# A change to a kernel

A Trainium2 kernel in raw Bass. Each change is traced through the code before it is run; then its result is given, and at the end why.

## The inputs

From the reference program:

~~~python
D_MODEL = 1024
BATCH = 1
SEQ = 1024
DEPTH = 1
DEC_BATCH = 8
DEC_SEQ = 1
PAST_LEN = 4096
PAGE_SIZE = 128
ATTN_WIDTH = D_MODEL // 2
POOL_WIDTH = D_MODEL - ATTN_WIDTH
N_HEADS = 8
HEAD_DIM = ATTN_WIDTH // N_HEADS
POOL_WINDOWS = (2, 4, 8, 16)
N_POOL_GROUPS = len(POOL_WINDOWS)
POOL_GROUP_DIM = POOL_WIDTH // N_POOL_GROUPS
POOL_STATE_LEN = max(POOL_WINDOWS) - 1
D_FF = -(-8 * D_MODEL // 768) * 256
IN_COLS = 3 * ATTN_WIDTH + N_HEADS + POOL_WIDTH
QBLOCK = 128
DEEPNORM_ALPHA = (2.0 * DEPTH) ** 0.25
DEEPNORM_BETA = (8.0 * DEPTH) ** -0.25
LN_EPS = 1e-5
NEG_INF = -1e30
kernel_name = "hymba_fox_poolformer_deepnorm_step"
~~~

The reference program's inputs, by name, type and shape:

~~~text
x_prompt: float32 [1, 1024, 1024]
x_sample: float32 [8, 1, 1024]
cache_k: float32 [1, 320, 128, 8, 64]
cache_v: float32 [1, 320, 128, 8, 64]
cache_logf: float32 [1, 320, 128, 8]
state_pool: float32 [1, 8, 15, 512]
page_table: int32 [8, 32]
w_in: float32 [1, 1024, 2056]
b_f: float32 [1, 8]
w_pool: float32 [1, 4, 128, 128]
pool_scale: float32 [1, 512]
w_o: float32 [1, 1024, 1024]
ln1_g: float32 [1, 1024]
ln1_b: float32 [1, 1024]
w_gate: float32 [1, 1024, 2816]
w_up: float32 [1, 1024, 2816]
w_down: float32 [1, 2816, 1024]
ln2_g: float32 [1, 1024]
ln2_b: float32 [1, 1024]
~~~

## The kernel

This version passes the check below. Parts that the changes do not touch are left out, as marked.

~~~python
from contextlib import ExitStack
import numpy as np
import concourse.bass as bass
from concourse import mybir
F32 = mybir.dt.float32
F32R = mybir.dt.float32r
I32 = mybir.dt.int32
U32 = mybir.dt.uint32
ALU = mybir.AluOpType
ACT = mybir.ActivationFunctionType
AX = mybir.AxisListType
P = 128
D = 1024
KC = D // P
ROWS = 1024
RT = ROWS // P
NB = 8
H = 8
HD = 64
AW = H * HD
PAIRS = H // 2
STEPS = 2 * RT
GROUPS = 4
# ... lines 24 to 42 left out
WS = 3
# ... lines 44 to 49 left out
TILES = list(range(3 * PAIRS)) + [3 * PAIRS + g for g in reversed(range(GROUPS))]
CATORDER = (0, 1, 2, 7, 6, 5, 3, 4)
SLOTS = PAIRS * STEPS
def product_steps():
    share = [RT + 4 - s % RT for s in range(STEPS) for _ in range(2)]
    chunks, last = {}, {}
    for p in range(PAIRS):
        positions = range(3 * p + 3, 3 * p + 6) if p + 1 < PAIRS else range(3 * PAIRS, NWT)
        steps = [(n, m, k) for n in positions for m in range(3) for k in range(KC)]
        at = 0
        for c in range(2 * STEPS):
            to = len(steps) * sum(share[:c + 1]) // sum(share)
            chunks[p, c] = steps[at:to]
            for n, m, k in steps[at:to]:
                last[n] = STEPS * p + c // 2
            at = to
    return chunks, last
CHUNKS, LASTSLOT = product_steps()
ENTRY = {n + WS: x for n, x in LASTSLOT.items() if n + WS < NWT}
# ... lines 69 to 89 left out
OINDEX = {ic: n for n, ic in enumerate(OUTPUT)}
# ... lines 91 to 108 left out
def sample_steps():
# ... lines 110 to 114 left out
    units = {step: TSTART + SPAN_S * n // (len(order) - 1) + 3 * (n >= parts("GU", 0)) for n, step in enumerate(order)}
# ... lines 116 to 125 left out
TINDEX = {step: n for n, step in enumerate(STREAM)}
# ... lines 127 to 142 left out
WTILE = {(kind, f): e for e, (kind, f, _) in enumerate(WORDER)}
class Chain:
    def __init__(self, eng, sem):
        self.eng, self.sem, self.n = eng, sem, 0
# ... lines 147 to 150 left out
def numbered(names):
    return {name: n for n, name in enumerate(names)}
def build(nc, t):
    ctx = ExitStack()
    with ctx:
        def sb(name, shape, dt=F32):
            return ctx.enter_context(nc.sbuf_tensor(name, shape, dt))
        def sem(name):
            return ctx.enter_context(nc.semaphore(name))
        XH = sb("XH", [P, KC, XW], F32R)
        XL = sb("XL", [P, KC, XW], F32R)
        WR = sb("WR", [P, WS, D])
        WH = sb("WH", [P, WS, D], F32R)
        WL = sb("WL", [P, WS, D], F32R)
        R2 = sb("R2", [P, 6, D], F32R)
        ACC = sb("ACC", [P, RT, D])
# ... lines 167 to 170 left out
        blkmask = sb("blkmask_sb", [P, H])
        gumask = sb("gumask_sb", [P, 2 * NB])
        QB = sb("QB", [P, AW])
        SC = sb("SC", [P, NPAGE, H])
        PR = sb("PR", [P, NPAGE, H])
# ... lines 176 to 179 left out
        wfH = sb("wfH", [P, KC, H], F32R)
        wfL = sb("wfL", [P, KC, H], F32R)
        bfc = sb("bfc", [H, 1])
        psc = sb("psc", [P, GROUPS])
        ones = sb("ones", [P, P])
# ... lines 185 to 213 left out
        def tile_slot(n):
            return (n + 2) % WS
        def output_bank(n):
            return PSM[:, n % 4, 0:OCW]
        def output_weights(m):
            if m == 2:
                lo = [WH[:, 2, :], WL[:, 2, :]]
                hi = [R2[:, 4, :], R2[:, 5, :]]
            else:
                part = (WH, WL) if m in (0, 3) else (R2, R2)
                at = 2 * (m in (1, 4))
                hi = [part[0][:, r, :] for r in range(2)]
                lo = [part[1][:, at + r, :] for r in range(2)]
# ... lines 227 to 229 left out
        def raw_weight(e):
            return (e + 2) % WS
        def weight_slot(kind, f):
            if kind == "D":
                return (WH[:, 2, :], WL[:, 2, :]) if f % 2 == 0 else (R2[:, 4, :], R2[:, 5, :])
            n = "GU".index(kind)
            return WH[:, n, :], WL[:, n, :]
# ... lines 237 to 243 left out
        xs_raw, wf_raw = sc[:, 2 * KC * NB:3 * KC * NB], sc[:, 3 * KC * NB:]
# ... lines 245 to 250 left out
        VST = AR[:, 8 * D:9 * D]
        KN = AR[:, 9 * D:10 * D]
        VN = [ACC[:, 5, :], AR[:, 7 * D:8 * D]]
        QX = ACC[:, 6, :]
        KX = [ACC[:, 7, :], ACC[:, 4, :]]
# ... lines 256 to 260 left out
        scanmask = VN[1]
        cum = PR[:].rearrange("p t h -> p (t h)")[:, 0:P]
        SST = sc[:, 0:NWT * NB].rearrange("p (j b) -> p j b", b=NB)
        KE_SLOTS = [ACC[:, 2, :], ACC[:, 3, :], WR[:, 2, :], WR[:, 1, :]]
        EARLY_SCORES = [PR[:], PDN[:].rearrange("p a q n -> p (a q n)").rearrange("p (t h) -> p t h", h=H)]
        WIN_AT = (8 * D + 8, 9 * D + 16)
        SN = AR[0:NB, 2 * D:2 * D + NWT * P]
        UN = WR[0:STATE, 2, AW:D]
        PROD = WR[32:32 + NB, 2, AW:D]
        XR = AR[:, 4 * D:8 * D].rearrange("p (i n) -> p i n", i=HRT)
        WP = QB[:].rearrange("p (g n) -> p g n", g=GROUPS)
        STT = WR[0:NB * STATE, 2, 0:AW]
# ... lines 273 to 280 left out
        def raw_product(n, m):
            kind, p = n % 3, n // 3
            dst = ACC[:, TILES[n] - 3 * PAIRS + GROUPS, :] if n >= 3 * PAIRS else (QX, KX[p % 2], VST)[kind]
            return dst[:, m * TH:min((m + 1) * TH, ROWS)]
# ... lines 285 to 293 left out
        LG2, LB2 = WR[:, 0, :], WR[:, 1, :]
# ... lines 295 to 313 left out
        U = numbered(order + [("w", 0)])
# ... lines 315 to 319 left out
        def raw_slot(e):
            return e % WS if e < KC + 2 * WS else 0
        def raw_count(e):
            return 16 * sum(raw_slot(n) == raw_slot(e) for n in range(e + 1))
        def x_entered(k):
            return 1 if k == 0 else k + 2
        xswf_ld, small_ld, raw_ld = sem("xswf_ld"), sem("small_ld"), [sem(f"raw_ld{n}") for n in range(WS)]
        consts, cons_hi = sem("consts"), sem("cons_hi")
        small_hi, small_lo = sem("small_hi"), sem("small_lo")
        ent_hi, ent_lo = sem("ent_hi"), sem("ent_lo")
        s_full, s_free, pt_full, pt_free, o_full, o_free = (
            sem(n) for n in ("s_full", "s_free", "pt_full", "pt_free", "o_full", "o_free"))
        tb_full, tb_free = sem("tb_full"), sem("tb_free")
        ob_full, ob_free = sem("ob_full"), sem("ob_free")
        dve_chain, pool_chain = sem("dve_chain"), sem("pool_chain")
# ... lines 335 to 341 stand in the diff
        mix_ld, stt_ld, sn_st = sem("mix_ld"), sem("stt_ld"), sem("sn_st")
        sd_done, lnew_done = sem("sd_done"), sem("lnew_done")
        cat_hi, cat_lo = sem("cat_hi"), sem("cat_lo")
        wo_ld, wo_hi, wo_lo = sem("wo_ld"), sem("wo_hi"), sem("wo_lo")
        x_ld, ln1_ld, qb_ld, gb_ld, vs_ld, vs_zero = (sem(n) for n in ("x_ld", "ln1_ld", "qb_ld", "gb_ld", "vs_ld", "vs_zero"))
        n1_var, n1_sd, n1_rs, n1_b, x1_hi, n1_alpha = (sem("n1_" + n) for n in ("var", "sd", "rs", "b", "hi", "alpha"))
        xr_ld = sem("xr_ld")
        ffn_ld = [sem(f"ffn_ld{n}") for n in range(WS)]
        ffn_hi, ffn_lo = sem("ffn_hi"), sem("ffn_lo")
        g_full, u_full, d_full, d_free = sem("g_full"), sem("u_full"), sem("d_full"), sem("d_free")
        silu_done, gu_done, hh_done, hl_done = sem("silu_done"), sem("gu_done"), sem("hh_done"), sem("hl_done")
        k_ld = [sem(f"k_ld{n}") for n in range(KS)]
# ... lines 354 to 364 left out
        e_ld, e_cs, e_gs, e_g1, e_sum, e_var, e_sd, e_rs, e_x1, e_t, e_xt, e_vec_ld = (
            sem("e_" + n) for n in ("ld", "cs", "gs", "g1", "sum", "var", "sd", "rs", "x1", "t", "xt", "vec_ld"))
        e_silu, e_hid, e_y, e_st = (sem("e_" + n) for n in ("silu", "hid", "y", "st"))
        block = ctx.enter_context(nc.Block())
        @block.sync
        def _(sp):
            def pages(n, ring, slot, cache, done, used=None, count=None):
                many = CH if ring is VR else KP
                numbers = [sp.value_load(page[0:1, bass.ds(n * many + j, 1)], min_val=0, max_val=POOL_PAGES - 1)
                           for j in range(many)]
                if used is not None:
                    sp.wait_ge(used, count)
# ... lines 377 to 384 stand in the diff
                    sp.wait_ge(ent_lo, before + 1)
                if e == 1 or e > KC:
                    src = t["w_in"][TILES[0 if e == 1 else e - KC]]
                else:
                    src = t["xT"][:, max(0, e - 1), :]
# ... lines 390 to 398 stand in the diff
            def query_weights(p):
                if p == 0:
                    sp.wait_ge(ent_lo, KC + WS + 1)
                elif p == 1:
                    sp.wait_ge(ent_lo, KC + 2 * WS)
                elif p == 2:
                    sp.wait_ge(qw_used, 1)
                else:
                    sp.wait_ge(ob_full, O["q", 0] + 1)
                sp.dma_start(KE_SLOTS[2 + p % 2], t["w_in"][3 * p]).then_inc(qw_ld[p % 2], 16)
            def early_keys(n):
                if n >= KE:
# ... lines 411 to 420 left out
            for e in range(WS, KC + 2 * WS):
                entry(e)
# ... lines 423 to 426 left out
            entry(KC + 2 * WS)
            query_weights(1)
            sp.wait_ge(cons_hi, 2)
            for dst, src in ((RC, t["rcnt"]), (SEL, t["sel"])):
                sp.dma_start(dst, src).then_inc(mix_ld, 16)
            query_weights(2)
            query_weights(3)
            for x, p, s in slots():
                if x == 6:
                    sp.wait_ge(tb_full, T["g", 1] + 1)
# ... lines 437 to 445 left out
                for n in range(2 * WS + 1, NWT):
                    if ENTRY[n - 1] + 2 == x:
                        entry(KC + n)
# ... lines 449 to 465 left out
            def output_load_raw(m):
                if m >= 1:
                    sp.wait_ge(wo_lo, m)
                sp.dma_start(WR[:, 0:2, :].rearrange("p a n -> p (a n)"), t["w_o4"][OCHUNK[m]]).then_inc(wo_ld, 16)
# ... lines 470 to 474 left out
            def weight_tile(e):
                kind, f, _ = WORDER[e]
                if e >= WS:
                    sp.wait_ge(ffn_lo, e - WS + 1)
                sp.dma_start(WR[:, raw_weight(e), :], weight_source(kind, f)).then_inc(ffn_ld[raw_weight(e)], 16)
            sp.wait_ge(ent_lo, KC + NWT)
# ... lines 481 to 485 left out
            for i in range(HRT):
                if i == 2:
                    sp.wait_ge(tb_full, T["ct", PAIRS - 1] + 1)
# ... lines 489 to 533 left out
            for u in range(LAST):
                b, o = divmod(u, WIN)
                for e in range(WS, len(WORDER)):
                    if WORDER[e - WS][2] + 3 == u:
# ... lines 538 to 588 left out
                else:
                    sp.wait_ge(n2_last, 1)
                sp.dma_start(t["y_p"][i * P:(i + 1) * P, :], ACC[:, i, :]).then_inc(y_st, 16)
            sp.wait_ge(y_st, 16 * RT)
            sp.wait_ge(e_st, 16)
            sp.wait_ge(misc_st, 16 * 4)
            sp.wait_ge(sn_st, 16 * 3)
            sp.wait_ge(kn_st, 16 * PAIRS)
            sp.wait_ge(vn_st, 16 * PAIRS)
        @block.gpsimd
        def _(pool):
            link = Chain(pool, pool_chain)
# ... lines 601 to 608 stand in the diff
                                        ).then_inc(logf_ld, 16)
            pool.dma_start(t["p_s"][:, 0:STATE - 1, :], t["state3"][:, 1:STATE, :]).then_inc(misc_st, 16)
            pool.wait_ge(f_done, 2)
            pool.dma_start(negF_d, fnf[:, 0:ROWS]).then_inc(negF_st, 16)
            pool.wait_ge(ob_free, O["ft"] + 1)
            pool.dma_start(t["f_p"].rearrange("(i p) h -> p i h", p=P), f_rows).then_inc(misc_st, 16)
            pool.dma_start(t["f_s"], f_new[:]).then_inc(misc_st, 16)
            def multiply(n):
                b, c = divmod(n, NKP)
                if n < EARLY:
                    pool.wait_ge(ke_ld[n % KE], 16 * KP * (n // KE + 1))
                    keys = KE_SLOTS[n % KE]
# ... lines 621 to 629 left out
            def entry_rest(n):
                e = KC + n
                pool.wait_ge(ent_hi, e + 1)
                pool.wait_ge(ent_lo, e)
                hi, lo = WH[:, tile_slot(n), :], WL[:, tile_slot(n), :]
                pool.tensor_tensor(lo, WR[:, raw_slot(e), :], hi.bitcast(F32), ALU.subtract).then_inc(ent_lo, 1)
            for x, p, s in slots():
# ... lines 637 to 644 left out
                for n in range(2 * WS, NWT):
# ... lines 646 to 652 left out
            for at in WIN_AT:
                pool.memset(AR[:, at - 8:at], 0.0).then_inc(pads, 1)
            pool.wait_ge(pads, 2)
            for g in reversed(range(GROUPS)):
                n = NWT - 1 - g
                pool.wait_ge(pt_free, 3 * n + 3)
                if g + 1 < GROUPS:
                    pool.wait_ge(s_full, U["w", g + 1] + 1)
                u = ACC[:, GROUPS + g, :]
                pool.tensor_copy(UT[:, g, 0:STATE], u[:, ROWS - STATE:]).then_inc(u_tail, 1)
                at = WIN_AT[0]
                link(pool.tensor_copy(AR[:, at:at + 1], u[:, 0:1]))
                ins = pool.tensor_tensor(AR[:, at + 1:at + ROWS], u[:, 1:], u[:, 0:ROWS - 1], ALU.add)
                for n in range(1, g + 1):
                    link(ins)
                    src, dst = WIN_AT[(n + 1) % 2], WIN_AT[n % 2]
                    ins = pool.tensor_tensor(AR[:, dst:dst + ROWS], AR[:, src:src + ROWS],
                                             AR[:, src - 2 ** n:src + ROWS - 2 ** n], ALU.add)
# ... lines 671 to 675 left out
            for c, dst in ((1, t["k_s"]), (2, t["v_s"])):
                pool.dma_start(dst.rearrange("b (p n) -> b p n", p=PAIRS), qkv[:, c]).then_inc(sn_st, 16)
            pool.dma_start(t["p_s"][:, STATE - 1, :], SN[:, 3 * PAIRS * P:]).then_inc(sn_st, 16)
            def rest(e):
# ... lines 680 to 682 left out
                pool.tensor_tensor(lo, WR[:, raw_weight(e), :], hi.bitcast(F32), ALU.subtract).then_inc(ffn_lo, 1)
# ... lines 684 to 702 left out
        def _(act):
            def entry_hi(e):
                act.wait_ge(raw_ld[raw_slot(e)], raw_count(e))
                if e == 1 or e > KC:
                    n = 0 if e == 1 else e - KC
                    if n >= WS:
                        act.wait_ge(pt_full, 3 * (n - WS) + 3)
                    dst = WH[:, tile_slot(n), :]
                else:
                    dst = XH[:, max(0, e - 1), 0:ROWS]
                act.copy(dst, WR[:, raw_slot(e), :]).then_inc(ent_hi, 1)
            def keep(n, m):
                act.wait_ge(pt_full, 3 * n + m + 1)
                if n == 0:
                    act.wait_ge(small_lo, 2)
                elif 3 <= n < 3 * PAIRS:
# ... lines 719 to 721 left out
                    elif kind == 2:
                        act.wait_ge(tb_full, T["vn", p - 1] + 1)
                    elif p >= 2:
                        act.wait_ge(conv_lo, 6 * (p - 2) + 6)
                        act.wait_ge(tb_full, T["kn", p - 2] + 1)
                elif n >= 3 * PAIRS:
                    g = TILES[n] - 3 * PAIRS
                    if g == 0:
                        act.wait_ge(tb_full, T["kn", PAIRS - 1] + 1)
# ... lines 731 to 739 left out
            def query_hi(p, hh):
                a = slice(64 * hh, 64 * hh + 64)
                act.wait_ge(pt_free, 9 * p + 3)
                if p >= 1:
                    act.wait_ge(s_full, U["s", STEPS * (p - 1) + RT * hh + RT - 1] + 1)
                act.copy(R2[a, 3 * hh, :], QX[a, :]).then_inc(conv_hi, 1)
            def key_hi(p, hh, n):
                a, b = slice(64 * hh, 64 * hh + 64), slice(64 - 64 * hh, 128 - 64 * hh)
                act.wait_ge(pt_free, 9 * p + 6)
                if p >= 1:
                    act.wait_ge(s_full, U["s", STEPS * (p - 1) + RT * hh + RT - 1] + 1)
                act.copy(R2[(a, b)[n], 3 * hh + 1, :], KX[p % 2][a, :]).then_inc(conv_hi, 1)
            def store_rows(kind, p):
                act.wait_ge(tb_free, T[kind, p] + 1)
                src, dst, stored = (KN, t["k_p"], kn_st) if kind == "kn" else (VN[p % 2], t["v_p"], vn_st)
                act.dma_start(dst[:, p * P:(p + 1) * P].rearrange("(i q) n -> q i n", q=P),
                              src.rearrange("q (i n) -> q i n", i=RT)).then_inc(stored, 16)
            def key_rows(p):
                act.wait_ge(tb_full, T["kn", p] + 1)
# ... lines 759 to 762 left out
            def keep_pair(p):
                act.wait_ge(tb_full, T["ct", p] + 1)
# ... lines 765 to 769 left out
            def output_hi(m):
# ... lines 771 to 773 left out
                elif m < 3:
                    act.wait_ge(pt_full, 3 * NWT)
                    act.wait_ge(s_full, U["s", SLOTS - 1] + 1)
                else:
                    act.wait_ge(o_full, OINDEX[(HRT - 1, 0) if m == 3 else (RT - 1, 1)] + 1)
                hi = (WH[:, 0:2, :], R2[:, 0:2, :], R2[:, 4:6, :], WH[:, 0:2, :], R2[:, 0:2, :])[m]
                act.copy(hi, WR[:, 0:2, :]).then_inc(wo_hi, 1)
            def cat_rows_hi(half, k):
                act.wait_ge(pt_full, 3 * NWT)
                if k < PAIRS:
                    act.wait_ge(tb_free, T["ct", k] + 1)
                else:
                    act.wait_ge(s_free, U["w", k - GROUPS] + 1)
                hc = slice(half * HALF, (half + 1) * HALF)
                act.copy(XH[:, k, hc], ACC[:, k, hc]).then_inc(cat_hi, 1)
# ... lines 789 to 797 stand in the diff
                keep(0, m)
            act.wait_ge(f_z, 1)
            act.activation(fb, fa, ACT.Exp, scale=-1.0).then_inc(f_t, 1)
            query_hi(0, 0)
            act.wait_ge(f_u, 1)
            act.activation(fa, fnf, ACT.Ln).then_inc(f_l, 1)
            for m in range(3):
                keep(1, m)
            key_hi(0, 0, 0)
            key_hi(0, 0, 1)
            query_hi(0, 1)
            key_hi(0, 1, 0)
            key_hi(0, 1, 1)
            entry_hi(KC + WS)
# ... lines 812 to 814 left out
            entry_hi(KC + WS + 1)
            entry_hi(KC + WS + 2)
            for x, p, s in slots():
# ... lines 818 to 834 left out
                if 0 <= v < SLOTS and v % 2:
                    w = (v % RT + 1) * P
                    act.wait_ge(tb_full, T["t", v] + 1)
# ... lines 838 to 853 left out
                for n in range(2 * WS, NWT):
                    if ENTRY[n] == x:
                        entry_hi(KC + n)
# ... lines 857 to 867 left out
            def tile_hi(e):
                kind, f, _ = WORDER[e]
                act.wait_ge(ffn_ld[raw_weight(e)], 16 * (e // WS + 1))
# ... lines 871 to 880 left out
                act.copy(weight_slot(kind, f)[0], WR[:, raw_weight(e), :]).then_inc(ffn_hi, 1)
# ... lines 882 to 884 left out
            def rows_hi(v):
                act.wait_ge(tb_full, T["x1", v] + 1)
# ... lines 887 to 983 left out
        def _(pe):
# ... lines 985 to 996 left out
            PARTS = ((0, 0), (0, 1), (1, 0))
            def product_step(n, m, k):
                w, x = (WH, WL), (XH, XL)
                if k == 0:
                    pe.wait_ge(ent_lo, entered(n))
                    if n >= 1:
                        pe.wait_ge(pt_free, 3 * n + m - 2)
                for a, b in PARTS:
                    ins = pe.matmul(third(n, m), w[a][:, tile_slot(n), k * P:(k + 1) * P], x[b][:, k, m * TH:(m + 1) * TH],
                                    start=(k == 0 and (a, b) == PARTS[0]), stop=(k == KC - 1 and (a, b) == PARTS[-1]))
                if k == KC - 1:
                    ins.then_inc(pt_full, 1)
            def product(n):
                for m in range(3):
                    for k in range(KC):
                        product_step(n, m, k)
            def turn(src, n=RT):
                for i in range(n):
                    ins = pe.transpose(TB[:, i * P:(i + 1) * P], src(i), ident[:])
# ... lines 1016 to 1034 stand in the diff
                pe.transpose(ob[:, i * H:(i + 1) * H], fz[:, i * P:(i + 1) * P], ident[0:H, 0:H])
            pe.transpose(ob[0:NB, RT * H:(RT + 1) * H], fz[:, ROWS:FRW], ident[0:H, 0:H]).then_inc(ob_full, 1)
            product(2)
            claim_tb(T["kn", 0])
            pe.wait_ge(pt_free, 6)
            turn(lambda i: KX[0][:, i * P:(i + 1) * P]).then_inc(tb_full, 1)
            pe.wait_ge(cons_hi, 2)
            def scores(x, p, s):
                hh, i = s // RT, s % RT
                if i == 0:
                    pe.wait_ge(conv_hi, 6 * p + 3 * hh + 3)
                    pe.wait_ge(conv_lo, 6 * p + 3 * hh + 3)
                ps, w = claim(U["s", x]), (i + 1) * P
# ... lines 1048 to 1056 left out
                ins.then_inc(s_full, 1)
# ... lines 1058 to 1068 left out
            def turn_pair(p):
                claim_tb(T["ct", p])
                pe.wait_ge(ob_free, O["pv", STEPS * p + STEPS - 1] + 1)
                turn(lambda i: AO[:, i * P:(i + 1) * P]).then_inc(tb_full, 1)
            def mixer(g):
                pe.wait_ge(d_done, GROUPS - g)
                ps, at = claim(U["w", g]), window(g)
                pe.wait_ge(mix_ld, 16 * 3)
                for half in range(2):
                    hc = slice(half * HALF, (half + 1) * HALF)
                    ins = pe.matmul(ps[:, hc], WP[:, g, :], AR[:, at + half * HALF:at + (half + 1) * HALF],
                                    start=True, stop=True)
                ins.then_inc(s_full, 1)
            def sample_queries(m):
                ob = claim_ob(O["q", m])
                for p in (2 * m, 2 * m + 1):
                    pe.wait_ge(qw_ld[p % 2], 16 * (p // 2 + 1))
                    for k in range(KC):
                        ins = pe.matmul(ob[0:NB, (p % 2) * P:(p % 2 + 1) * P], xs_raw[:, k * NB:(k + 1) * NB],
                                        KE_SLOTS[2 + p % 2][:, k * P:(k + 1) * P], start=(k == 0), stop=(k == KC - 1))
                    ins.then_inc(ob_full if p % 2 else qw_used, 1)
            for x, p, s in slots():
# ... lines 1091 to 1094 left out
                if x == 2:
                    pe.wait_ge(suf_scan, 2)
                    ob = claim_ob(O["c"])
                    for m in range(2):
                        ins = pe.matmul(ob[:, m * H:(m + 1) * H], cum, suftot[:, m, :], start=True, stop=True)
                    ins.then_inc(ob_full, 1)
                if x in (4, 5):
                    pe.wait_ge(ob_free, O["c"] + 1)
                    claim_tb(T["g", x - 4])
                    turn(lambda h: LS[:, x - 4, h * P:(h + 1) * P]).then_inc(tb_full, 1)
                if s == 1 and p < PAIRS:
                    claim_tb(T["vn", p])
                    pe.wait_ge(pt_free, 9 * p + 9)
                    turn(lambda i: VST[:, i * P:(i + 1) * P]).then_inc(tb_full, 1)
                if s == 2 and p >= 1:
                    turn_pair(p - 1)
                if s == 11 and p + 1 < PAIRS:
                    claim_tb(T["kn", p + 1])
                    pe.wait_ge(pt_free, 9 * p + 15)
                    turn(lambda i: KX[(p + 1) % 2][:, i * P:(i + 1) * P]).then_inc(tb_full, 1)
# ... lines 1115 to 1118 left out
                if 0 <= v < SLOTS:
                    claim_tb(T["t", v])
                    pe.wait_ge(e_done, v + 1)
                    turn(lambda i: L[v % 2][:, i * P:(i + 1) * P], n=v % RT + 1).then_inc(tb_full, 1)
# ... lines 1123 to 1129 left out
            def turn_sample(m):
# ... lines 1131 to 1134 left out
                ins.then_inc(tb_full, 1)
# ... lines 1136 to 1147 left out
            ins.then_inc(tb_full, 1)
# ... lines 1149 to 1155 left out
            def rows_turn(v):
                claim_tb(T["x1", v])
                pe.wait_ge(n1_b, v + 1)
                turn(lambda k: ACC[:, v, k * P:(k + 1) * P]).then_inc(tb_full, 1)
# ... lines 1160 to 1162 left out
            for n, (i, c) in enumerate(OUTPUT):
# ... lines 1164 to 1170 left out
                for r, k in enumerate(CATORDER):
# ... lines 1172 to 1175 left out
                    for at, (a, b) in enumerate(PARTS):
                        ins = pe.matmul(output_bank(n), (XH, XL)[a][:, k, i * P:(i + 1) * P], wo[b][k // 4][:, k % 4, :],
                                        start=(r == 0 and at == 0), stop=(r == KC - 1 and at == 2))
# ... lines 1179 to 1191 left out
            def first_unit(u):
# ... lines 1193 to 1202 left out
                for k in (2 * (n % 4), 2 * (n % 4) + 1):
                    for at, (a, b) in enumerate(PARTS):
                        ins = pe.matmul(PSM[:, bank, :], (hi, lo)[a][:, k * P:(k + 1) * P],
                                        (XH, XL)[b][:, k, half * HALF:(half + 1) * HALF],
                                        start=(k == 0 and at == 0), stop=(k == KC - 1 and at == 2))
                if half == 1 and n % 4 == 3:
                    ins.then_inc(g_full if kind == "G" else u_full, 1)
            def product_unit(kind, f, k):
# ... lines 1211 to 1221 left out
                for n, (a, b) in enumerate(PARTS):
# ... lines 1223 to 1228 left out
            def down_unit(j, n):
# ... lines 1230 to 1237 left out
                for r in range(PAIR):
                    w = weight_slot("D", 2 * j + r)
                    for m, (a, b) in enumerate(PARTS):
# ... lines 1241 to 1244 left out
            def spread_maximum(b):
                pe.wait_ge(m_dg, b + 1)
                pe.matmul(PSM[:, 7, 0:H], ones[0:H, :], dg[:], start=True, stop=True).then_inc(m_b, 1)
            def denominator(b):
                pe.wait_ge(m_sum, b * 2 + 2)
                pe.matmul(PSM[:, 7, 16:17], PD[:].rearrange("p a n -> p (a n)"), ones[:, 0:1], start=True, stop=False)
                pe.matmul(PSM[:, 7, 16:17], PND[:].rearrange("p a n -> p (a n)"), ones[:, 0:1],
# ... lines 1252 to 1261 left out
            def to_columns(b):
                pe.wait_ge(am_done, b + 1)
                pe.wait_ge(den_inv, b + 1)
                for c in range(AW // P):
                    ins = pe.matmul(PSM[:, 7, 32 + c:33 + c], AM[:, c * P:(c + 1) * P], ones[:, 0:1], start=True, stop=True)
# ... lines 1267 to 1317 left out
            def sample_sum(g):
                pe.wait_ge(e_gs, g + 1)
                for i in range(min(4, FT - 4 * g)):
                    ins = pe.matmul(PSM[:, 7, 2 * NB * i:2 * NB * (i + 1)], gu_s[:, i * P:(i + 1) * P], gumask[:],
                                    start=True, stop=True)
                ins.then_inc(e_sum, 1)
            def sample(u):
                if u in SUMS:
                    sample_sum(SUMS.index(u))
                for step, at in SUNIT.items():
                    if at == u:
# ... lines 1329 to 1352 left out
        def _(dve):
            link = Chain(dve, dve_chain)
            def entry_lo(e):
                dve.wait_ge(ent_hi, e + 1)
                if e == 1 or e > KC:
                    n = 0 if e == 1 else e - KC
                    hi, lo = WH[:, tile_slot(n), :], WL[:, tile_slot(n), :]
                else:
                    hi, lo = (part[:, max(0, e - 1), 0:ROWS] for part in (XH, XL))
                dve.tensor_tensor(lo, WR[:, raw_slot(e), :], hi.bitcast(F32), ALU.subtract).then_inc(ent_lo, 1)
            def query_lo(p, hh):
                a, b = slice(64 * hh, 64 * hh + 64), slice(64 - 64 * hh, 128 - 64 * hh)
                dve.wait_ge(conv_hi, 6 * p + 3 * hh + 1)
                dve.tensor_tensor(R2[b, 3 * hh, :], QX[a, :], R2[a, 3 * hh, :].bitcast(F32), ALU.subtract
                                  ).then_inc(conv_lo, 1)
            def key_lo(p, hh, n):
                a, b = slice(64 * hh, 64 * hh + 64), slice(64 - 64 * hh, 128 - 64 * hh)
                dve.wait_ge(conv_hi, 6 * p + 3 * hh + 2)
                dve.tensor_tensor(R2[(a, b)[n], 3 * hh + 2, :], KX[p % 2][a, :], R2[a, 3 * hh + 1, :].bitcast(F32),
                                  ALU.subtract).then_inc(conv_lo, 1)
# ... lines 1373 to 1387 left out
            def mixer_input(g):
                at = window(g)
                win, u = AR[:, at:at + ROWS], ACC[:, GROUPS + g, :]
                dve.wait_ge(u_win, GROUPS - g)
                dve.wait_ge(mix_ld, 16 * 3)
                link(dve.tensor_tensor(win[:, 0:16], win[:, 0:16], RC[:, g, :], ALU.mult))
                link(dve.tensor_tensor(win[:, 0:16], win[:, 0:16], u[:, 0:16], ALU.subtract))
                dve.scalar_tensor_tensor(out=win[:, 16:], in0=win[:, 16:], scalar=0.5 ** (g + 1), in1=u[:, 16:],
                                         op0=ALU.mult, op1=ALU.subtract).then_inc(d_done, 1)
            def mixer_output(g):
                dve.wait_ge(s_full, U["w", g] + 1)
                dve.wait_ge(u_tail, GROUPS - g)
                dve.tensor_scalar(ACC[:, GROUPS + g, :], S, psc[:, g:g + 1], None, ALU.mult).then_inc(s_free, 1)
            def output_lo(m):
                dve.wait_ge(wo_hi, m + 1)
                hi, lo = output_weights(m)
                for r in range(2):
                    raw = WR[:, r, :].rearrange("p (k n) -> p k n", n=OCW)
                    ins = dve.tensor_tensor(lo[r], raw, hi[r].bitcast(F32), ALU.subtract)
                ins.then_inc(wo_lo, 1)
            def cat_rows_lo(half, r):
                k = CATORDER[r]
                hc = slice(half * HALF, (half + 1) * HALF)
                dve.wait_ge(cat_hi, half * KC + r + 1)
                dve.tensor_tensor(XL[:, k, hc], ACC[:, k, hc], XH[:, k, hc].bitcast(F32), ALU.subtract
                                  ).then_inc(cat_lo, 1)
            def keep_sample(m):
# ... lines 1415 to 1427 stand in the diff
            for m, bank in enumerate((0, 1, 4)):
                ins = dve.tensor_scalar(fz[:, m * TH:(m + 1) * TH], PSM[0:H, bank, 0:TH], bfc[:], None, ALU.add)
                ins.then_inc(tb_free if m == 2 else s_free if m == 1 else dve_chain, 1)
            link.n += 1
            dve.wait_ge(dve_chain, link.n)
            dve.wait_ge(s_free, 1)
            dve.wait_ge(tb_free, 1)
            dve.scalar_tensor_tensor(out=fa, in0=fz, scalar=-1.0, in1=fz, op0=ALU.mult, op1=ALU.max).then_inc(f_z, 1)
            dve.wait_ge(f_t, 1)
            dve.tensor_scalar(fnf, fb, 1.0, None, ALU.add).then_inc(f_u, 1)
            query_lo(0, 0)
            dve.wait_ge(f_l, 1)
            link(dve.tensor_scalar(fnf, fnf, -1.0, None, ALU.add))
            link(dve.tensor_tensor(fnf, fb, fnf, ALU.subtract))
            link(dve.tensor_tensor(fa, fa, fnf, ALU.add))
            link(dve.tensor_single_scalar(fz, fz, 0.0, ALU.min))
            dve.tensor_tensor(fz, fz, fa, ALU.subtract).then_inc(f_done, 1)
            dve.wait_ge(f_done, 1)
            link(dve.tensor_tensor_scan(fnf[:, 0:ROWS], fone, fz[:, 0:ROWS], 0.0, ALU.mult, ALU.subtract))
# ... lines 1447 to 1450 left out
            dve.wait_ge(small_lo, 2)
            link(dve.tensor_copy(f_rows.rearrange("p i h -> p (i h)"), OB[:, 0:RT * H]))
# ... lines 1453 to 1456 left out
            for n in range(WS):
                entry_lo(KC + WS + n)
            for x, p, s in slots():
                if x < SLOTS:
                    hh, i = s // RT, s % RT
                    w = (i + 1) * P
                    dve.wait_ge(s_full, U["s", x] + 1)
                    if i == 0:
                        dve.wait_ge(nf_ld[hh], 16 * (p + 1))
                    if x >= 2:
                        dve.wait_ge(tb_full, T["t", x - 2] + 1)
# ... lines 1468 to 1485 left out
                if x == 2:
                    dve.wait_ge(suf_scan, 2)
                    dve.wait_ge(ob_full, O["c"] + 1)
                    for m in range(2):
                        ls = LS[:, m, :].rearrange("p (h k) -> p h k", h=H)
                        tot = OB[:, m * H:(m + 1) * H].rearrange("p (h o) -> p h o", o=1).to_broadcast([P, H, P])
                        ins = dve.tensor_tensor(ls, tot, ls, ALU.subtract)
                    ins.then_inc(ob_free, 1)
                if x in (4, 5):
                    m = x - 4
                    dve.wait_ge(tb_full, T["g", m] + 1)
                    dve.tensor_copy(GT[:, m, :].rearrange("p (r h) -> p r h", h=H),
                                    TB.rearrange("p (h r) -> p r h", h=H)).then_inc(tb_free, 1)
                if s == 1 and p < PAIRS:
                    dve.wait_ge(tb_full, T["vn", p] + 1)
# ... lines 1501 to 1504 left out
                if 0 <= v < SLOTS:
                    if v % 2 == 0:
                        w = (v % RT + 1) * P
                        dve.wait_ge(tb_full, T["t", v] + 1)
# ... lines 1509 to 1516 left out
                    if ERED[n] == x and EMUL.index(EMUL[n]) != n:
                        reduce_keys(n)
                if x in MIXSLOT:
                    mixer_output(MIXSLOT[x])
                v = x - 2
                if v >= 0:
                    q, r = divmod(v, STEPS)
                    hh, i = r // RT, r % RT
                    dve.wait_ge(ob_full, O["pv", v] + 1)
                    dve.wait_ge(inv_done, v + 1)
                    if r == 0 and q >= 1:
                        dve.wait_ge(tb_full, T["ct", q - 1] + 1)
                    dve.tensor_scalar(AO[:, i * P + hh * HD:i * P + hh * HD + HD], OB[:, 0:HD],
# ... lines 1530 to 1535 stand in the diff
                if x + 1 in MIXSLOT:
                    mixer_input(MIXSLOT[x + 1])
                if x == SLOTS - 2:
                    output_lo(0)
            def output(n):
                i, c = OUTPUT[n]
                dve.wait_ge(o_full, n + 1)
                cols = slice(c * OCW, (c + 1) * OCW)
                dve.scalar_tensor_tensor(out=ACC[:, i, cols], in0=(XR if i < HRT else ACC)[:, i, cols], scalar=ALPHA,
                                         in1=output_bank(n), op0=ALU.mult, op1=ALU.add).then_inc(o_free, 1)
            def statistics(i, rows, src, done):
                for half in range(2):
                    ins = dve.bn_stats(st[0:rows, half, :], src[:, half * HALF:(half + 1) * HALF])
                link(ins)
                link(dve.bn_aggr(mv[0:rows, i, :], st[0:rows, :, :].rearrange("p a n -> p (a n)")))
                dve.tensor_scalar(sd[0:rows, i, 1:2], mv[0:rows, i, 1:2], EPS, None, ALU.add).then_inc(done, 1)
            def inverse(i, rows, done):
                link(dve.reciprocal(rs[0:rows, i, 0:1], sd[0:rows, i, 0:1]))
# ... lines 1554 to 1557 left out
            def row_scale(i):
                link(dve.bn_aggr(mv[:, i, :], st[:].rearrange("p a n -> p (a n)")))
# ... lines 1560 to 1562 left out
                link(dve.scalar_tensor_tensor(out=ACC[:, i, :], in0=ACC[:, i, :], scalar=mv[:, i, 0:1], in1=LG,
                                              op0=ALU.subtract, op1=ALU.mult))
# ... lines 1565 to 1570 left out
            def rows_lo(v):
                cols = slice(v * P, (v + 1) * P)
                dve.wait_ge(x1_hi, v + 1)
                dve.tensor_tensor(XL[:, :, cols], TB.rearrange("p (k n) -> p k n", k=KC),
                                  XH[:, :, cols].bitcast(F32), ALU.subtract).then_inc(tb_free, 1)
            def row_maximum(b):
# ... lines 1577 to 1582 left out
                link(dve.scalar_tensor_tensor(out=score, in0=score, scalar=SCALE, in1=GB[:], op0=ALU.mult, op1=ALU.add))
                link(dve.tensor_reduce(mxp[:], score.rearrange("p t h -> p h t"), AX.X, ALU.max))
                dve.tensor_tensor(mxp[0:NB, :], mxp[0:NB, :], LNEW[:, bass.ds(b, 1), :].rearrange("p o h -> p (o h)"),
                                  ALU.max).then_inc(m_max, 1)
            def head_maximum(b):
                dve.wait_ge(m_t, b + 1)
                link(dve.tensor_reduce(gm[:], PSM[0:H, 6, 0:P], AX.X, ALU.max))
# ... lines 1590 to 1597 left out
            def sample_inputs():
                dve.wait_ge(tb_free, T["sn", 1] + 1)
                qkv = SN[:, 0:3 * PAIRS * P].rearrange("b (p c n) -> b c p n", p=PAIRS, c=3)
                link(dve.tensor_tensor(PROD.rearrange("b (p n) -> b p n", p=PAIRS), qkv[:, 0], qkv[:, 1], ALU.mult))
                link(dve.tensor_reduce(snew[:], PROD.rearrange("b (h n) -> b h n", h=H), AX.X, ALU.add))
                link(dve.scalar_tensor_tensor(out=snew[:], in0=snew[:], scalar=SCALE, in1=f_new[:],
                                              op0=ALU.mult, op1=ALU.subtract))
# ... lines 1605 to 1614 left out
            for g in range(GROUPS):
                ins = dve.scalar_tensor_tensor(out=SD[:, g, :], in0=SS[:, g, :], scalar=0.5 ** (g + 1), in1=us[:, g, :],
                                               op0=ALU.mult, op1=ALU.subtract)
            ins.then_inc(sd_done, 1)
            dve.wait_ge(tb_full, T["un"] + 1)
# ... lines 1620 to 1627 left out
            for n in range(len(OUTPUT)):
# ... lines 1629 to 1645 left out
                if n in ROWEND or i >= HRT and c == 2:
                    dve.wait_ge(o_free, n + 1)
                    if i < HRT:
                        half_statistics(i, 0)
                        link(half_statistics(i, 1))
                    else:
                        link(half_statistics(i, int(c == 2)))
# ... lines 1653 to 1667 left out
            def subtract_maximum(b):
                dve.wait_ge(m_b, b + 1)
                link(dve.tensor_copy(Mb[:], PSM[:, 7, 0:H]))
                dve.tensor_tensor(PR[:], scores_of(b), Mb[:].rearrange("p (o h) -> p o h", o=1).to_broadcast([P, NPAGE, H]),
                                  ALU.subtract).then_inc(m_sub, 1)
                dve.tensor_tensor(lsub[:], LNEW[:, bass.ds(b, 1), :].rearrange("p o h -> p (o h)"), Mb[0:NB, :],
                                  ALU.subtract).then_inc(m_sub, 1)
            def sum_probabilities(b):
                dve.wait_ge(m_exp, b * 2 + 2)
                link(dve.tensor_reduce(psum_row[:], PR[:].rearrange("p t h -> p h t"), AX.X, ALU.add))
                for dst, src, rows in ((PD, psum_row, P), (PND, PN, NB)):
                    dve.tensor_copy(dst[0:rows, :, 0:H], src[0:rows, :].rearrange("p (o h) -> p o h", o=1
# ... lines 1680 to 1683 left out
            def own_heads(b):
                dve.wait_ge(v_used, b * NCH + NCH)
                dve.wait_ge(den_inv, b + 1)
                dve.scalar_tensor_tensor(out=AM.rearrange("p (h n) -> p h n", h=H),
                                         in0=PSM[:, 6, :].rearrange("p (h n) -> p h n", h=H), scalar=rden[:],
                                         in1=blkmask[:].rearrange("p (h o) -> p h o", o=1).to_broadcast([P, H, HD]),
# ... lines 1690 to 1698 left out
            def hidden_lo(f):
                dve.wait_ge(hh_done, f + 1)
                dve.tensor_tensor(R2[:, 2 * (f % 2) + 1, :], GU, R2[:, 2 * (f % 2), :].bitcast(F32), ALU.subtract
# ... lines 1702 to 1757 left out
            def sample_mean(n, done):
                for q in range(4):
# ... lines 1760 to 1764 left out
                    if q == 1:
                        link(ins)
                link(ins)
                statistics(RT, NB, xs2, done)
            def sample_scale(n):
# ... lines 1770 to 1772 left out
                link(dve.tensor_scalar(xs2, xs2, rs[0:NB, RT, 0:1], rs[0:NB, RT, 1:2], ALU.mult, ALU.add))
# ... lines 1774 to 1785 left out
            for u in range(LAST):
# ... lines 1787 to 1801 left out
                if u == (NB - 2) * WIN + ROWMAX + 2:
                    link(dve.memset(CSP, 0.0))
                if u == (NB - 1) * WIN + SUBTRACT + 2:
                    dve.wait_ge(m_sub, 2 * NB)
                    link(dve.memset(hidp, 0.0))
# ... lines 1807 to 1839 left out
def kernel(x_prompt, x_sample, cache_k, cache_v, cache_logf, state_pool, page_table, w_in, b_f, w_pool, pool_scale,
# ... lines 1841 to 1843 left out
    def chunked(a):
        return a.reshape(KC, P, -1).transpose(1, 0, 2)
    def tiles(a, width):
        c = chunked(a)
        return c.reshape(P, KC, -1, width).transpose(2, 0, 1, 3).reshape(-1, P, KC * width)
    arr = {name: np.asarray(a) for name, a in locals().items() if name in (
# ... lines 1850 to 1853 left out
    wf, u = win[:, 3 * AW:3 * AW + H], win[:, 3 * AW + H:]
    pair_order = np.concatenate([m[:, p * P:(p + 1) * P] for p in range(PAIRS) for m in (q, k, v)] + [u], axis=1)
    table = arr["page_table"].reshape(-1)
    def sample_stream():
        out = np.zeros((len(STREAM), P, 2 * D), np.float32)
        for n, (kind, g, r) in enumerate(STREAM):
            if kind in "WD":
# ... lines 1861 to 1863 left out
                out[n] = rows.reshape(2, P, D).transpose(1, 0, 2).reshape(P, -1)
            else:
                width = min(HALF, DFF - g * HALF)
                m = np.stack([chunked(arr[w][0])[:, :, g * HALF:(g + 1) * HALF] for w in ("w_gate", "w_up")], axis=1)
                rounds = HALF // width
                m = m[:, :, 2 * rounds * r:2 * rounds * (r + 1)].reshape(P, 2, rounds, 2, width)
                out[n] = m.transpose(0, 2, 1, 3, 4).reshape(P, -1)
        return out
    row = np.arange(P)
    blkmask = np.zeros((P, H), np.float32)
    for j in range(4):
        for h in range(H):
            blkmask[32 * j + h, h] = 1
    gumask = np.zeros((P, 2 * NB), np.float32)
    for j in range(4):
# ... lines 1879 to 1886 stand in the diff
        w = 2 ** (g + 1)
        rcnt[:, g] = 1.0 / np.minimum(np.arange(16) + 1, w)
        for b in range(NB):
            sel[b, STATE - (w - 1):, g, b] = 1
    newmask = np.where(np.eye(NB, dtype=bool)[:, :, None], 0, NEG) * np.ones((1, 1, H))
    ins = {
        "xT": chunked(x.T), "xsT": chunked(xs.T).reshape(P, -1), "x": x, "xs": xs,
        "w_in": tiles(pair_order, P), "wf": chunked(wf).reshape(P, -1), "bf": arr["b_f"].reshape(H, 1),
        "w_pool": arr["w_pool"][0].transpose(1, 0, 2), "pscale": arr["pool_scale"].reshape(GROUPS, P).T,
        "ws": sample_stream(), "w_o4": tiles(arr["w_o"][0], OCW),
        "ffn": np.stack([tiles(arr["w_gate"][0], P), tiles(arr["w_up"][0], P), arr["w_down"][0].reshape(FT, P, D)], axis=1),
        "cache_k": arr["cache_k"].reshape(POOL_PAGES, P, AW), "cache_v": arr["cache_v"].reshape(POOL_PAGES, P, AW),
        "logf": arr["cache_logf"][0].transpose(0, 2, 1).reshape(POOL_PAGES, H * P),
        "state": arr["state_pool"].reshape(NB * STATE, AW),
        "page": table.reshape(1, -1), "page_row": table.reshape(2, P).T,
# ... lines 1902 to 1908 stand in the diff
            "k_s": (NB, AW), "v_s": (NB, AW), "f_s": (NB, H), "p_s": (NB, STATE, AW)}
    nc = bacc.Bacc("TRN2", target_bir_lowering=False, num_devices=1)
    arrays = {name: np.ascontiguousarray(a) for name, a in ins.items()}
    t = {name: nc.dram_tensor(name, a.shape, mybir.dt.from_np(a.dtype), kind="ExternalInput").ap()
         for name, a in arrays.items()}
    for name, shape in outs.items():
        t[name] = nc.dram_tensor(name, shape, F32, kind="ExternalOutput").ap()
    t["state3"] = t["state"].rearrange("(b s) n -> b s n", s=STATE)
    build(nc, t)
    r = run_bass_kernel_spmd(nc, [arrays], core_ids=[0]).results[0]
    return (r["y_p"].reshape(1, ROWS, D), r["y_s"].reshape(NB, 1, D),
            r["k_p"].reshape(1, 1, ROWS, H, HD), r["v_p"].reshape(1, 1, ROWS, H, HD), r["f_p"].reshape(1, 1, ROWS, H),
            r["p_p"].reshape(1, 1, STATE, AW), r["k_s"].reshape(1, NB, 1, H, HD), r["v_s"].reshape(1, NB, 1, H, HD),
            r["f_s"].reshape(1, NB, 1, H), r["p_s"].reshape(1, NB, STATE, AW))
~~~

## The check

Each version is built for the chip and then run in the instruction-level simulator with its race detector on. The run must end, and the outputs must be finite and agree with the reference within bounds. A version can fail by a data race, a semaphore race, a deadlock, NaN or inf, wrong values, a read of memory that it has not written, or a refusal by the build. The simulator fills memory that was never written with NaN and refuses most reads of bytes that still belong to an earlier tile.

## Change 1, to the kernel above

~~~diff
--- before.py
+++ after.py
@@ -335,7 +335,7 @@
         f_z, f_t, f_u, f_l, f_done = (sem("f_" + n) for n in ("z", "t", "u", "l", "done"))
         negF_st, g_st, misc_st = sem("negF_st"), sem("g_st"), sem("misc_st")
         nf_ld = [sem("nf_ld0"), sem("nf_ld1")]
-        idx_ld, logf_ld = sem("idx_ld"), sem("logf_ld")
+        idx_ld, logf_ld, mask_done = sem("idx_ld"), sem("logf_ld"), sem("mask_done")
         suf_scan, conv_hi, conv_lo = sem("suf_scan"), sem("conv_hi"), sem("conv_lo")
         kn_st, vn_st, e_done, inv_done = sem("kn_st"), sem("vn_st"), sem("e_done"), sem("inv_done")
         pads, u_win, u_tail, d_done = sem("pads"), sem("u_win"), sem("u_tail"), sem("d_done")
@@ -377,8 +377,6 @@
                 for j, p in enumerate(numbers):
                     sp.dma_start(ring[slot][:, j * AW:(j + 1) * AW],
                                  cache[bass.ds(p, 1), :, :].rearrange("a p n -> (a p) n")).then_inc(done[slot], 16)
-            for dst, src in ((xs_raw, t["xsT"]), (wf_raw, t["wf"])):
-                sp.dma_start(dst, src).then_inc(xswf_ld, 16)
             def entry(e):
                 if e >= WS:
                     before = max(n for n in range(e) if raw_slot(n) == raw_slot(e))
@@ -390,9 +388,12 @@
                 sp.dma_start(WR[:, raw_slot(e), :], src).then_inc(raw_ld[raw_slot(e)], 16)
             def row_bias(p, hh):
                 sp.dma_start(NF[hh], negF_d[2 * p + hh:2 * p + hh + 1, :].to_broadcast([P, ROWS])).then_inc(nf_ld[hh], 16)
-            for e in range(WS):
-                entry(e)
-            for dst, src in ((bfc[:], t["bf"]), (scanmask, t["scanmask"]), (cum, t["cum"]),
+            entry(0)
+            for dst, src in ((wf_raw, t["wf"]), (xs_raw, t["xsT"])):
+                sp.dma_start(dst, src).then_inc(xswf_ld, 16)
+            entry(1)
+            entry(2)
+            for dst, src in ((bfc[:], t["bf"]), (cum, t["cum"]),
                              (ident[:], t["ident"]), (causal, t["causal"]), (psc[:], t["pscale"]),
                              (gumask[:], t["gumask"]), (page[:], t["page"]), (LNEW[:], t["newmask"]), (blkmask[:], t["blkmask"])):
                 sp.dma_start(dst, src).then_inc(small_ld, 16)
@@ -601,8 +602,11 @@
             for tile, value in ((ones, 1.0), (PN, 0.0)):
                 pool.memset(tile[:], value).then_inc(consts, 1)
             pool.memset(eps[:], EPS).then_inc(consts, 1)
+            link(pool.memset(scanmask, 1.0))
+            pool.memset(scanmask.rearrange("p (h k) -> p h k", h=H)[:, :, 0:1], 0.0).then_inc(mask_done, 1)
             pool.dma_start(page_row[:], t["page_row"]).then_inc(idx_ld, 16)
             pool.wait_ge(idx_ld, 16)
+            pool.wait_ge(ent_hi, KC)
             for m in range(2):
                 pool.indirect_dma_start(LF[:, m, :], None, t["logf"],
                                         bass.IndirectOffsetOnAxis(ap=page_row[:, m:m + 1].bitcast(U32), axis=0)
@@ -789,9 +793,11 @@
             act.wait_ge(xswf_ld, 32)
             act.copy(XH[:, :, ROWS:], xs_raw.rearrange("p (k n) -> p k n", k=KC)).then_inc(small_hi, 1)
             act.copy(wfH[:].rearrange("p k n -> p (k n)"), wf_raw).then_inc(small_hi, 1)
-            for e in range(KC + WS):
+            entry_hi(0)
+            act.wait_ge(ent_hi, 2)
+            for e in range(2, KC + WS):
                 entry_hi(e)
-            act.wait_ge(small_ld, 16 * 10)
+            act.wait_ge(small_ld, 16 * 9)
             act.copy(identR[:], ident[:]).then_inc(cons_hi, 1)
             act.copy(causalR[:], causal).then_inc(cons_hi, 1)
             for m in range(3):
@@ -1016,19 +1022,26 @@
                 return ins
             w, x = (wfH, wfL), (XH, XL)
             fbank = [PSM[0:H, bank, 0:TH] for bank in (0, 1, 4)]
-            pe.wait_ge(small_lo, 2)
             for k in range(KC):
-                pe.wait_ge(ent_lo, x_entered(k))
-                for m in range(3):
-                    for n, (a, b) in enumerate(PARTS):
+                if k == 0:
+                    pe.wait_ge(ent_hi, 1)
+                    pe.wait_ge(small_hi, 2)
+                    pe.wait_ge(small_lo, 1)
+                else:
+                    pe.wait_ge(ent_lo, x_entered(k))
+                for at, (a, b) in enumerate(((0, 0), (1, 0), (0, 1))):
+                    if k == 0 and at == 2:
+                        pe.wait_ge(small_lo, 2)
+                        pe.wait_ge(ent_lo, 1)
+                    for m in range(3):
                         ins = pe.matmul(fbank[m], w[a][:, k, :], x[b][:, k, m * TH:(m + 1) * TH],
-                                        start=(k == 0 and n == 0), stop=(k == KC - 1 and n == 2))
-                    if k == KC - 1 and m >= 1:
-                        ins.then_inc((s_full, tb_full)[m - 1], 1)
+                                        start=(k == 0 and at == 0), stop=(k == KC - 1 and at == 2))
+                        if k == KC - 1 and at == 2 and m >= 1:
+                            ins.then_inc((s_full, tb_full)[m - 1], 1)
                 for m in range(3):
                     product_step(0, m, k)
             product(1)
-            pe.wait_ge(small_ld, 16 * 10)
+            pe.wait_ge(small_ld, 16 * 9)
             pe.wait_ge(f_done, 1)
             ob = claim_ob(O["ft"])
             for i in range(RT):
@@ -1415,13 +1428,16 @@
                 dve.wait_ge(tb_full, T["sn", m] + 1)
                 dve.tensor_copy(SN[:, m * D:(m + 1) * D], TB[0:NB, :]).then_inc(tb_free, 1)
             dve.wait_ge(small_hi, 2)
+            dve.tensor_tensor(wfL[:].rearrange("p k n -> p (k n)"), wf_raw,
+                              wfH[:].rearrange("p k n -> p (k n)").bitcast(F32), ALU.subtract).then_inc(small_lo, 1)
             dve.tensor_tensor(XL[:, :, ROWS:], xs_raw.rearrange("p (k n) -> p k n", k=KC), XH[:, :, ROWS:].bitcast(F32),
                               ALU.subtract).then_inc(small_lo, 1)
-            dve.tensor_tensor(wfL[:].rearrange("p k n -> p (k n)"), wf_raw,
-                              wfH[:].rearrange("p k n -> p (k n)").bitcast(F32), ALU.subtract).then_inc(small_lo, 1)
-            for e in range(KC + WS):
+            entry_lo(0)
+            dve.wait_ge(raw_ld[1], 16)
+            dve.tensor_copy(WH[:, tile_slot(0), :], WR[:, 1, :]).then_inc(ent_hi, 1)
+            for e in range(1, KC + WS):
                 entry_lo(e)
-            dve.wait_ge(small_ld, 16 * 10)
+            dve.wait_ge(small_ld, 16 * 9)
             link(dve.memset(fone, 1.0))
             dve.wait_ge(s_full, U["F"] + 1)
             dve.wait_ge(tb_full, T["F"] + 1)
@@ -1530,6 +1546,7 @@
                                       rinv[:, v % 2:v % 2 + 1], None, ALU.mult).then_inc(ob_free, 1)
                 if x < 2:
                     dve.wait_ge(logf_ld, 32)
+                    dve.wait_ge(mask_done, 1)
                     link(dve.tensor_tensor_scan(LS[:, x, :], scanmask, LF[:, x, :], 0.0, ALU.mult, ALU.add))
                     dve.tensor_copy(suftot[:, x, :], LS[:, x, :].rearrange("p (h k) -> p h k", h=H)[:, :, P - 1]
                                     ).then_inc(suf_scan, 1)
@@ -1879,8 +1896,6 @@
         for b in range(NB):
             gumask[32 * j + b, NB * (j // 2) + b] = 1
     cum = ((row[:, None] // NPAGE == row[None, :] // NPAGE) & (row[:, None] >= row[None, :])).astype(np.float32)
-    scanmask = np.ones((P, H, P), np.float32)
-    scanmask[:, :, 0] = 0
     rcnt = np.zeros((P, GROUPS, 16), np.float32)
     sel = np.zeros((NB, STATE, GROUPS, NB), np.float32)
     for g in range(GROUPS):
@@ -1902,7 +1917,7 @@
         "ln1_g": arr["ln1_g"], "ln1_b": arr["ln1_b"], "ln2_g": arr["ln2_g"], "ln2_b": arr["ln2_b"],
         "ident": np.eye(P, dtype=np.float32),
         "causal": np.where(row[None, :] <= row[:, None], 0, NEG).astype(np.float32),
-        "blkmask": blkmask, "gumask": gumask, "cum": cum, "scanmask": scanmask.reshape(P, -1), "rcnt": rcnt,
+        "blkmask": blkmask, "gumask": gumask, "cum": cum, "rcnt": rcnt,
         "sel": sel.reshape(NB * STATE, GROUPS, NB), "newmask": newmask.astype(np.float32),
     }
     outs = {"y_p": (ROWS, D), "y_s": (NB, D), "k_p": (ROWS, AW), "v_p": (ROWS, AW), "f_p": (ROWS, H), "p_p": (STATE, AW),
~~~

### Trace

1. The hunks in order:
   - Names: adds semaphore `mask_done`.
   - SP start: the two `xswf_ld` loads move behind `entry(0)`, with `wf_raw` first. `entry(1)` and `entry(2)` follow. The `scanmask` load leaves the `small_ld` list.
   - Pool: two memsets build `scanmask`, signalled by `mask_done`. A wait `ent_hi >= KC` precedes the `LF` gathers.
   - ACT: `entry_hi(1)` is replaced by a wait for `ent_hi` 2. The `small_ld` wait falls to 144.
   - PE: the forget-gate products into banks 0, 1, 4 are reordered to part outside, `m` inside, with finer waits at k=0. The `small_ld` wait falls to 144.
   - DVE: the two `small_lo` writes swap. DVE makes the `WH` copy of entry 1 and increments `ent_hi`. The `small_ld` wait falls to 144.
   - DVE scan: waits for `mask_done`.
   - Host: `scanmask` is removed from the arrays and inputs.

2. `small_ld`. The new list is bfc, cum, ident, causal, psc, gumask, page, LNEW, blkmask: 9 loads, total 144. The three printed waits all ask `16 * 9`, the full total, so no partial count of DMAs in flight is used. SP must also order its `value_load(page...)` behind the page load. The printed `sp.wait_ge(cons_hi, 2)` ahead of the slots loop does this indirectly, since ACT's `cons_hi` copies follow its wait for `small_ld` 144. No printed wait still asks 160.

3. SP order. `entry(0)`, `entry(1)`, `entry(2)` have e < WS = 3 and therefore no wait. Slots are 0, 1, 2, each with its own `raw_ld`. `xswf_ld` reaches 32 from two loads, and ACT waits for 32, so their order does not matter. `entry(3)` uses slot 0, before = 0, and waits `ent_lo >= 1`. `entry(4)` uses slot 1 and waits `ent_lo >= 2`. The last initial entry, e = 13, has before = 10 and waits for 11. The loads ahead of `entry(3)` wait on nothing, so none of them can block.

4. `ent_hi` now has two incrementing engines. Can a wait be met by the wrong one? ACT: `entry_hi(0)` waits `raw_ld[0]` 16, writes `XH[:, 0, 0:ROWS]` and gives 1. It then stands at `act.wait_ge(ent_hi, 2)`. DVE: `entry_lo(0)` starts with `dve.wait_ge(ent_hi, e + 1)`, that is 1, so DVE passes only after ACT's increment. It then waits `raw_ld[1]` 16 and its copy gives 2. ACT's next increment comes from `entry_hi(2)`, after it has seen 2, and gives 3. The sequence ACT 1, DVE 2, ACT 3, 4, ... is forced by waits. At e = 10 the count is 11, as before. The PE wait for 1 can be met only by ACT's entry 0. The wait at 2 in ACT closes the race suspicion.

5. Does DVE's write of entry 1 land where its readers look? `tile_slot(0)` = 2, so it writes `WH[:, 2, :]` from `WR[:, 1, :]`, and `raw_slot(1)` = 1. `entry_lo(1)` waits `ent_hi >= 2`, which is the copy's own completion. This matters because the Trainium skill says DVE's DRAIN does not make a same-engine read-after-write safe without a semaphore. Only then does it read the same `hi` and write `WL[:, 2, :]`. The raw slot is reloaded by `entry(4)` after `ent_lo` 2, hence after both DVE reads. `raw_ld[1]` cannot pass 16 earlier. The next writer of `WH` slot 2 is entry n = 3, which waits `pt_full` 3, after product 0. The copy is SBUF to SBUF, F32 to F32R with [128, 1024] on both sides; DVE already writes F32R in `WL`, so destination and engine suit it.

6. Is there a cycle between ACT and DVE at the start? ACT needs `xswf_ld` 32, from SP without waits, and gives `small_hi` 2. DVE needs `small_hi` 2, does `wfL`, then sample `XL`, then `entry_lo(0)`, which needs `ent_hi` 1 from ACT. ACT then waits for DVE's copy, which needs only `raw_ld[1]`. No cycle. ACT `entry_hi(2)` needs `raw_ld[2]`, already issued. DVE `entry_lo(2)` needs `ent_hi` 3. For e = 3, SP waits `ent_lo` 1, given by `entry_lo(0)`.

7. PE at k = 0. Part (0,0) reads wfH and XH[:, 0, all columns]. `small_hi` 2 covers wfH and the sample columns `XH[:, :, ROWS:]`; `ent_hi` 1 covers columns 0 to 1023. Part (1,0) reads `wfL`; the swapped DVE order makes `small_lo` 1 the `wfL` write. Part (0,1) reads XL block 0 with sample columns; it waits `small_lo` 2 and `ent_lo` 1 first. Both `small_lo` increments come from DVE, whose queue is strict FIFO. For k = 1, `x_entered` is 3: entry 2 writes block 1. For k = 7 it is 9: entry 8 writes block 7. Since `ent_lo` e+1 follows `ent_hi` e+1, XH is covered too.

8. PSUM flags. Each of banks 0, 1, 4 takes its `start` at k = 0, at = 0, and `stop` at k = 7, at = 2. A `start` clears only its own bank on the written quadrant, and the three banks differ, so interleaving m keeps every partial sum. `third` is left out, but these products already alternated with the gate products per k, and no new bank is named. The last pass runs m = 0, 1, 2. `s_full` comes on m = 1 and `tb_full` on m = 2. Matmuls complete in program order by the Trainium skill's TensorE section, so m = 0 is finished at `s_full`. DVE waits for both before reading banks 0, 1, 4. One increment each remains, so the counts hold.

9. `product_step(0, m, 0)` still waits `ent_lo >= entered(0)` before it reads WH and WL slot 2. The body of `entered` is left out, but entry 1 still gives the second `ent_lo`, from the same instruction. No value of that semaphore changed meaning.

10. `scanmask` is `VN[1]` = AR[:, 7D:8D], 1024 columns. The first memset writes ones. `link` puts the second behind it on `pool_chain`, so the zeros cannot be overtaken. The view [128, 8, 1] picks columns 0, 128, ..., 896, exactly the former host array's zeros. `mask_done` comes on the second memset, and DVE waits for 1 before the scan at x = 0 and x = 1. The first DVE write to VN[1] visible by its role is the pair 1 value transposition, at x = 17 or later, behind both scans. Is an earlier user of these bytes possible? The former DMA filled the same bytes from the start, with no wait before it, and they had to survive until the scans. The new interval stays inside that span.

11. Pool waits `ent_hi >= 8`. It needs ACT entries 2 to 7, whose loads need `ent_lo` up to 5. None of the printed lines in that chain waits on Pool: SP waits on `ent_lo`, DVE on `ent_hi`, `small_hi` and `raw_ld[1]`, ACT on `raw_ld`, `xswf_ld` and `ent_hi`. The gathers come later, and DVE still waits `logf_ld` 32 before reading `LF`. `negF` stores still follow on Pool, and `nf_ld` consumers wait through them. No cycle closes.

12. Host: the only load of `t["scanmask"]` shown is gone with its array. One semaphore is added. Growth in SBUF is nil.

13. Weighing: no printed fault remains. The riskiest access is DVE's write of `WH` slot 2 with its shared `ent_hi` increment, closed by `entry_lo(0)`'s wait for 1 ahead and ACT's wait for 2 behind. The residual risk is a wait on the old `small_ld` total in a line left out, which would hang. The forecast is a pass.

Verdict before the run: it passes the check (chance of passing: 85 in 100).

### Result

The version passed the check. It also gave the right result on a Trainium2 chip.

## Why change 1 passed

A near version read memory that it had not written, or went out of bounds:

~~~text
RuntimeError: Attempt to read data for sbuf tensor XH (id: 6) accessed memory that's uninitialized
~~~

From that version to this one:

~~~diff
--- before.py
+++ after.py
@@ -1025,4 +1025,5 @@
             for k in range(KC):
                 if k == 0:
+                    pe.wait_ge(ent_hi, 1)
                     pe.wait_ge(small_hi, 2)
                     pe.wait_ge(small_lo, 1)
~~~

The easiest place to break was the first forget-gate product. PE used to wait `ent_lo` at `x_entered(0)` = 1 before every part at k = 0. That also covered `XH[:, 0, 0:ROWS]`, since `entry_lo(0)` itself waits for `ent_hi` 1. The change starts parts (0, 0) and (1, 0), both of which read `XH`, before `ent_lo` 1. The line that keeps this right is `pe.wait_ge(ent_hi, 1)`. Its only possible source is ACT's `entry_hi(0)`, because DVE's own `ent_hi` increment follows `entry_lo(0)`, which waits for 1.

The near version lacked exactly that line and read uninitialised bytes of `XH`. Its two remaining waits do not cover block 0. `small_hi` 2 covers `XH[:, :, ROWS:]` and `wfH`, and `small_lo` 1 now covers only `wfL`. Both can be met while ACT's 1024-column copy of entry 0 has not finished, or has not started. The message names `XH` but no instruction; the reader is likely the part (0, 0) matmul at k = 0. The deciding rule comes from the code and the message: each operand needs a wait that covers its writer, directly or indirectly. The near version on a chip is not run.

The trace in hindsight. The forecast was right. Step 7 decided it: "`ent_hi` 1 covers columns 0 to 1023" is the wait whose absence made the near version fail, and step 4 shows that only ACT's entry 0 can meet it. Step 13 ranked DVE's `WH` slot 2 write as riskiest, while the near version broke at the `XH` read that step 7 had closed. Steps 2, 8, 9 and 10 rested partly on left-out lines: the page wait, `third`, `entered`, and DVE's writes to `VN[1]`. The pass settles for the checker that no wait on the old `small_ld` total hangs.

To carry over. When a single wait on a late product is split into finer waits so that a matmul can start earlier, list every operand slice of the early parts and match each to a wait that covers its writer, directly or indirectly, including slices that the old wait covered only indirectly.
